# Filler matmuls on the Tensor engine in the layer-0 modulation, pool and LayerNorm stretch, with one column sum issued in two parts

A Trainium2 kernel in raw Bass, reviewed for correctness before it was run.

## The reference

~~~python
import jax, jax.numpy as jnp
from jax import lax
import numpy as np
D_MODEL = 1024
BATCH = 1
SEQ = 512
DEPTH = 2
DEC_BATCH = 1
DEC_SEQ = 32
PAST_LEN = 1024
CHUNK = 64
N_EVEN = (DEPTH + 1) // 2
N_ODD = DEPTH // 2
D_A = D_MODEL // 2
D_B = D_MODEL // 2
CONV_A_WIDTH = 31
POOL_WINDOWS = (2, 4, 8, 16)
N_POOL_GROUPS = len(POOL_WINDOWS)
D_POOL_GROUP = D_B // N_POOL_GROUPS
POOL_BUF = max(POOL_WINDOWS) - 1
D_IN_EVEN = 2 * D_A + D_B
D_C = D_MODEL
CONV_C_WIDTH = 3
PEER_HEADS = 8
PEER_NKEYS = 128
PEER_EXPERTS = PEER_NKEYS * PEER_NKEYS
PEER_TOPK = 16
PEER_DQ = 256
PEER_DHALF = PEER_DQ // 2
PEER_BLOCK = 128
N_MOD = 6
EPS = 1e-6
kernel_name = 'hybrid_conv_pool_peer_stream_step'
def rmsnorm(x, g):
    xf = x.astype(jnp.float32)
    y = xf * lax.rsqrt(jnp.mean(xf * xf, axis=-1, keepdims=True) + EPS)
    return (y * g.astype(jnp.float32)).astype(x.dtype)
def layernorm(x, g, b):
    xf = x.astype(jnp.float32)
    mu = jnp.mean(xf, axis=-1, keepdims=True)
    var = jnp.mean(jnp.square(xf - mu), axis=-1, keepdims=True)
    y = (xf - mu) * lax.rsqrt(var + EPS)
    return (y * g.astype(jnp.float32) + b.astype(jnp.float32)).astype(x.dtype)
def depthwise_causal_conv(ext, w):
    c = ext.shape[-1]
    return lax.conv_general_dilated(ext, w[:, None, :].astype(ext.dtype), window_strides=(1,),
                                    padding='VALID', dimension_numbers=('NWC', 'WIO', 'NWC'),
                                    feature_group_count=c)
def multiscale_pool(ext, pos0, t):
    p = POOL_BUF
    xf = ext.astype(jnp.float32)
    cs = jnp.concatenate([jnp.zeros_like(xf[:, :1]), jnp.cumsum(xf, axis=1)], axis=1)
    pos = pos0 + jnp.arange(t)
    outs = []
    for gi, w in enumerate(POOL_WINDOWS):
        sl = slice(gi * D_POOL_GROUP, (gi + 1) * D_POOL_GROUP)
        s = cs[:, p + 1:p + 1 + t, sl] - cs[:, p + 1 - w:p + 1 - w + t, sl]
        cnt = jnp.minimum(w, pos + 1).astype(jnp.float32)
        outs.append(s / cnt[None, :, None])
    return jnp.concatenate(outs, axis=-1).astype(ext.dtype)
def mix_even(h, prev_a, prev_b, pos0, w_in, dw_a, db_a, ln_g, ln_b, w_pool, pool_scale, w_out):
    bsz, t, _ = h.shape
    p = h @ w_in
    a_lin, a_gate, b_in = p[..., :D_A], p[..., D_A:2 * D_A], p[..., 2 * D_A:]
    a = a_lin * jax.nn.sigmoid(a_gate)
    ext_a = jnp.concatenate([prev_a, a], axis=1)
    a_conv = depthwise_causal_conv(ext_a, dw_a) + db_a
    a_out = jax.nn.silu(layernorm(a_conv, ln_g, ln_b))
    ext_b = jnp.concatenate([prev_b, b_in], axis=1)
    pooled = (multiscale_pool(ext_b, pos0, t) - b_in).reshape(bsz, t, N_POOL_GROUPS, D_POOL_GROUP)
    b_out = jnp.einsum('btgc,gcd->btgd', pooled, w_pool).reshape(bsz, t, D_B) * pool_scale
    y = jnp.concatenate([a_out, b_out], axis=-1) @ w_out
    return y, ext_a[:, -(CONV_A_WIDTH - 1):], ext_b[:, -POOL_BUF:]
def mix_odd(h, prev_c, w_in, dw_c, w_out):
    p = h @ w_in
    bg, cg, xt = p[..., :D_C], p[..., D_C:2 * D_C], p[..., 2 * D_C:]
    ext = jnp.concatenate([prev_c, cg * xt], axis=1)
    y = (bg * depthwise_causal_conv(ext, dw_c)) @ w_out
    return y, ext[:, -(CONV_C_WIDTH - 1):]
def peer(h, wq, k1, k2, u, v):
    bsz, t, d = h.shape
    m = bsz * t
    pad = (-m) % PEER_BLOCK
    blocks = jnp.pad(h.reshape(m, d), ((0, pad), (0, 0))).reshape(-1, PEER_BLOCK, d)
    def block_fn(hb):
        q = (hb @ wq).reshape(PEER_BLOCK, PEER_HEADS, PEER_DQ)
        s1 = jnp.einsum('phd,hkd->phk', q[..., :PEER_DHALF], k1)
        s2 = jnp.einsum('phd,hkd->phk', q[..., PEER_DHALF:], k2)
        v1, i1 = lax.top_k(s1, PEER_TOPK)
        v2, i2 = lax.top_k(s2, PEER_TOPK)
        cand = (v1[..., :, None] + v2[..., None, :]).reshape(PEER_BLOCK, PEER_HEADS, PEER_TOPK * PEER_TOPK)
        cidx = (i1[..., :, None] * PEER_NKEYS + i2[..., None, :]).reshape(PEER_BLOCK, PEER_HEADS, PEER_TOPK * PEER_TOPK)
        sc, sel = lax.top_k(cand, PEER_TOPK)
        eidx = jnp.take_along_axis(cidx, sel, axis=-1)
        g = jax.nn.softmax(sc.astype(jnp.float32), axis=-1).astype(hb.dtype)
        act = jax.nn.gelu(jnp.einsum('phkd,pd->phk', u[eidx], hb))
        return jnp.einsum('phk,phkd->pd', g * act, v[eidx])
    out = lax.map(block_fn, blocks).reshape(-1, d)[:m]
    return out.reshape(bsz, t, d)
def run_trunk(x, c, prev_a, prev_b, prev_c, pos0, norm_mix_g, norm_ffn_g, w_ada, b_ada,
              w_in_even, dw_a, db_a, ln_a_g, ln_a_b, w_pool, pool_scale, w_out_even,
              w_in_odd, dw_c, w_out_odd, peer_wq, peer_k1, peer_k2, peer_u, peer_v, final_g):
    new_a, new_b, new_c = [], [], []
    c_act = jax.nn.silu(c)
    for l in range(DEPTH):
        mod = c_act @ w_ada[l] + b_ada[l]
        sh1, sc1, g1, sh2, sc2, g2 = [mm[:, None, :] for mm in jnp.split(mod, N_MOD, axis=-1)]
        h = rmsnorm(x, norm_mix_g[l]) * (1 + sc1) + sh1
        i = l // 2
        if l % 2 == 0:
            y, sa, sb = mix_even(h, prev_a[i], prev_b[i], pos0, w_in_even[i], dw_a[i], db_a[i],
                                 ln_a_g[i], ln_a_b[i], w_pool[i], pool_scale[i], w_out_even[i])
            new_a.append(sa)
            new_b.append(sb)
        else:
            y, scc = mix_odd(h, prev_c[i], w_in_odd[i], dw_c[i], w_out_odd[i])
            new_c.append(scc)
        x = x + g1 * y
        h = rmsnorm(x, norm_ffn_g[l]) * (1 + sc2) + sh2
        x = x + g2 * peer(h, peer_wq[l], peer_k1[l], peer_k2[l], peer_u[l], peer_v[l])
    return rmsnorm(x, final_g), jnp.stack(new_a), jnp.stack(new_b), jnp.stack(new_c)
def setup_inputs(seed: int = 0) -> dict:
    key = jax.random.key(seed)
    ks = jax.random.split(key, 32)
    f32 = jnp.float32
    def nrm(k, shape, scale):
        return jax.random.normal(k, shape, f32) * scale
    return {
        'x_prompt': nrm(ks[0], (BATCH, SEQ, D_MODEL), 1.0),
        'x_sample': nrm(ks[1], (DEC_BATCH, DEC_SEQ, D_MODEL), 1.0),
        'state_conv_a': nrm(ks[2], (N_EVEN, DEC_BATCH, CONV_A_WIDTH - 1, D_A), 0.5),
        'state_pool_b': nrm(ks[3], (N_EVEN, DEC_BATCH, POOL_BUF, D_B), 0.5),
        'state_conv_c': nrm(ks[4], (N_ODD, DEC_BATCH, CONV_C_WIDTH - 1, D_C), 0.5),
        'c_prompt': nrm(ks[5], (BATCH, D_MODEL), 1.0),
        'c_sample': nrm(ks[6], (DEC_BATCH, D_MODEL), 1.0),
        'norm_mix_g': 1.0 + nrm(ks[7], (DEPTH, D_MODEL), 0.05),
        'norm_ffn_g': 1.0 + nrm(ks[8], (DEPTH, D_MODEL), 0.05),
        'w_ada': nrm(ks[9], (DEPTH, D_MODEL, N_MOD * D_MODEL), 0.5 * D_MODEL ** -0.5),
        'b_ada': nrm(ks[10], (DEPTH, N_MOD * D_MODEL), 0.02),
        'w_in_even': nrm(ks[11], (N_EVEN, D_MODEL, D_IN_EVEN), D_MODEL ** -0.5),
        'dw_a': nrm(ks[12], (N_EVEN, CONV_A_WIDTH, D_A), CONV_A_WIDTH ** -0.5),
        'db_a': nrm(ks[13], (N_EVEN, D_A), 0.02),
        'ln_a_g': 1.0 + nrm(ks[14], (N_EVEN, D_A), 0.05),
        'ln_a_b': nrm(ks[15], (N_EVEN, D_A), 0.02),
        'w_pool': nrm(ks[16], (N_EVEN, N_POOL_GROUPS, D_POOL_GROUP, D_POOL_GROUP), D_POOL_GROUP ** -0.5),
        'pool_scale': 1.0 + nrm(ks[17], (N_EVEN, D_B), 0.1),
        'w_out_even': nrm(ks[18], (N_EVEN, D_A + D_B, D_MODEL), (D_A + D_B) ** -0.5),
        'w_in_odd': nrm(ks[19], (N_ODD, D_MODEL, 3 * D_C), D_MODEL ** -0.5),
        'dw_c': nrm(ks[20], (N_ODD, CONV_C_WIDTH, D_C), CONV_C_WIDTH ** -0.5),
        'w_out_odd': nrm(ks[21], (N_ODD, D_C, D_MODEL), D_C ** -0.5),
        'peer_wq': nrm(ks[22], (DEPTH, D_MODEL, PEER_HEADS * PEER_DQ), D_MODEL ** -0.5),
        'peer_k1': nrm(ks[23], (DEPTH, PEER_HEADS, PEER_NKEYS, PEER_DHALF), PEER_DHALF ** -0.5),
        'peer_k2': nrm(ks[24], (DEPTH, PEER_HEADS, PEER_NKEYS, PEER_DHALF), PEER_DHALF ** -0.5),
        'peer_u': nrm(ks[25], (DEPTH, PEER_EXPERTS, D_MODEL), D_MODEL ** -0.5),
        'peer_v': nrm(ks[26], (DEPTH, PEER_EXPERTS, D_MODEL), PEER_HEADS ** -0.5),
        'final_g': 1.0 + nrm(ks[27], (D_MODEL,), 0.05),
    }
def reference(x_prompt, x_sample, state_conv_a, state_pool_b, state_conv_c, c_prompt, c_sample,
              norm_mix_g, norm_ffn_g, w_ada, b_ada, w_in_even, dw_a, db_a, ln_a_g, ln_a_b,
              w_pool, pool_scale, w_out_even, w_in_odd, dw_c, w_out_odd,
              peer_wq, peer_k1, peer_k2, peer_u, peer_v, final_g):
    bp = x_prompt.shape[0]
    dt = x_prompt.dtype
    zero_a = jnp.zeros((N_EVEN, bp, CONV_A_WIDTH - 1, D_A), dt)
    zero_b = jnp.zeros((N_EVEN, bp, POOL_BUF, D_B), dt)
    zero_c = jnp.zeros((N_ODD, bp, CONV_C_WIDTH - 1, D_C), dt)
    y_prompt, pa_a, pa_b, pa_c = run_trunk(
        x_prompt, c_prompt, zero_a, zero_b, zero_c, 0, norm_mix_g, norm_ffn_g, w_ada, b_ada,
        w_in_even, dw_a, db_a, ln_a_g, ln_a_b, w_pool, pool_scale, w_out_even,
        w_in_odd, dw_c, w_out_odd, peer_wq, peer_k1, peer_k2, peer_u, peer_v, final_g)
    y_sample, sa_a, sa_b, sa_c = run_trunk(
        x_sample, c_sample, state_conv_a, state_pool_b, state_conv_c, PAST_LEN, norm_mix_g, norm_ffn_g,
        w_ada, b_ada, w_in_even, dw_a, db_a, ln_a_g, ln_a_b, w_pool, pool_scale, w_out_even,
        w_in_odd, dw_c, w_out_odd, peer_wq, peer_k1, peer_k2, peer_u, peer_v, final_g)
    return (y_prompt, y_sample, pa_a, pa_b, pa_c, sa_a, sa_b, sa_c)
_drawn_inputs = setup_inputs
def setup_inputs(seed=0):
    import zlib
    import numpy as np
    out = dict(_drawn_inputs(seed))
    spreads = {}
    factors = {'state_pool_b': 4.306,
     'db_a': 6.307,
     'ln_a_g': 4.324,
     'ln_a_b': 7.647,
     'norm_ffn_g': 3.044}
    for name, (base, spread) in spreads.items():
        noise = np.random.default_rng([zlib.crc32(name.encode()), seed]).standard_normal(out[name].shape)
        drawn = base * np.exp(spread * noise) if base else spread * noise
        out[name] = __import__('jax').numpy.asarray(drawn.astype(out[name].dtype))
    for name, factor in factors.items():
        out[name] = (out[name] * factor).astype(out[name].dtype)
    return out
~~~

## The kernel before

This version passed the check below.

Parts that the change does not touch are left out, as marked.

~~~python
from contextlib import ExitStack, contextmanager
import numpy as np
import concourse.bass as bass
from concourse import mybir
ALU = mybir.AluOpType
ACT = mybir.ActivationFunctionType
AX = mybir.AxisListType
F32 = mybir.dt.float32
F16 = mybir.dt.float16
U32 = mybir.dt.uint32
P = 128
D = 1024
KD = D // P
LAYERS = 2
NP_, NS_ = 512, 32
T = NP_ + NS_
HALF = T // 2
DA = 512
KA = DA // P
WA, WC = 31, 3
WINDOWS = (2, 4, 8, 16)
PB = max(WINDOWS) - 1
HEADS, NKEYS, TOPK = 8, 128, 16
NQ = 2 * HEADS
EPS = 1e-6
NEG = float(np.float32(-3.0e38))
SLOT = 4096
RING = 4
PAIRS = 4
U_SCALE, W_SCALE = 32.0, 16.0
GROUPS = NKEYS // 4
BODIES = GROUPS // 2
AHEAD = GROUPS
SUB = 8
BATCH = 2 * SUB
QBUF = 4
SAMPLE = 4
ROUTE = (SAMPLE, 0, 1, 2, 3)
SPAN = {SAMPLE: 4, 0: 7, 1: 7, 2: 6, 3: 6}
TILE_BATCHES = {t: (NS_ if t == SAMPLE else P) // BATCH for t in ROUTE}
NBATCH = sum(TILE_BATCHES.values())
ADA_SLOTS, IN_SLOTS, OUT_SLOTS, Q_SLOTS = 12, (3, 6), 2, 4
BEFORE = ((5, 4), (5 + GROUPS + 6, 4 + GROUPS + 6))
EARLY = 4
FIRST_SLOTS = (0, 2, 1, 3)
TURNS = 2 * ADA_SLOTS // 4 + 1
SOLO = 7
WARM = 18
LEAD = (0, 1, 2, 4, 5)
BETWEEN = (3, 6, 7, 8, 9, 10, 11)
FREE_FROM, LAST_FREE = 9, 14
CORNER = max(WINDOWS)
ODD_ORDER = (2, 3, 4, 5, 0, 1)
EA_PAD, EB_PAD, EC_PAD = WA - 1, PB, WC - 1
EA_W, EB_W, EC_W = T + 2 * EA_PAD, T + 2 * EB_PAD, T + 2 * EC_PAD
VECTORS = [("norm_mix_g", LAYERS * KD), ("norm_ffn_g", LAYERS * KD), ("b_ada", LAYERS * 6 * KD), ("db_a", KA),
           ("ln_a_g", KA), ("ln_a_b", KA), ("pool_scale", KA), ("final_g", KD), ("dw_a", KA * WA),
           ("dw_c", KD * WC), ("c", KD * 2)]
VEC_AT = {}
VEC_N = 0
# ... lines 61 to 77 left out
def loop(eng, times, *steps):
    with eng.Fori(0, times) as turn:
# ... lines 80 to 83 left out
        for (c, per), start in zip(steps, starts):
            c.turns.pop()
            assert c.n - start == per, (c.n - start, per)
            c.n = start + per * times
# ... lines 88 to 124 left out
BLOCK_AT, GATE_AT, TURN_AT, U_USES = _u_phase()
FIRST_BATCH = {}
for _t in ROUTE:
    FIRST_BATCH[_t] = sum(TILE_BATCHES[x] for x in ROUTE[:ROUTE.index(_t)])
TURN_NO = {_t: ROUTE.index(_t) + 1 for _t in ROUTE}
# ... lines 130 to 141 left out
QUERY_AT, SCORE_AT = _query_phase()
def place(u):
    return u % (PAIRS - 1) if u < FIRST_USES else u % PAIRS
def ada_group(s):
    return (s % 2, s // 2, 2) if s < EARLY else (s // 4 + 1, s % 4, 4)
def rows_by(turn):
    return 2 * (turn + 1) if turn < 2 else 4 * turn
def ada_buffer(s):
    if s < EARLY:
        return FIRST_SLOTS.index(s), None
    i = s - EARLY
    if i in (2, 3):
        return 2 + i, None
# ... lines 155 to 159 left out
CHUNK_AT = {c: 1 + n for n, c in enumerate(LEAD + BETWEEN)}
POOL_AT = 1 + len(CHUNK_AT)
FIRST_USES = POOL_AT + KA
# ... lines 163 to 184 left out
RESIDUAL, Q_ACT, U_USE, U_ACT = _schedule()
def build(nc, xT, vectors, state_a, state_b, state_c, w_pool, keys, whole_w, split_w, U, V,
          out_y, out_ap, out_as, out_bp, out_bs, out_cp, out_cs, gates_dram, act_dram, x_dram):
    with ExitStack() as ctx:
        def sb(name, shape, dt=F32):
            return ctx.enter_context(nc.sbuf_tensor(name, shape, dt))
        def sem(name):
            return ctx.enter_context(nc.semaphore(name))
        X = sb("X", [P, KD, T])
        H = sb("H", [P, KD, T])
        ACCF = sb("ACC", [P, KD * T])
        ACC = ACCF[:, :].rearrange("p (k t) -> p k t", k=KD)
# ... lines 197 to 200 left out
        wpool = sb("wpool", [P, KA, P])
        ones = sb("ones", [P, P])
        ident = sb("ident", [P, P])
        iota = sb("iota", [P, TOPK])
# ... lines 205 to 210 left out
        def part(at, *shape, dt=F32):
# ... lines 212 to 214 left out
            if dt is not F32:
                v = v.bitcast(dt)
            names = "abcd"[:len(shape)]
            if len(shape) > 1:
                sizes = {k: s for k, s in zip(names, shape)}
                v = v.rearrange(f"p ({' '.join(names)}) -> p {' '.join(names)}", **sizes)
# ... lines 221 to 230 left out
        EA = part(0, KA, EA_W)
        EB = part(2416, KA, EB_W)
        CONV = part(4712, KA, EB_W)
        YC = part(7008, KA, T)
        SQ = part(9184, KA, T)
        SG = part(11360, 2, T)
        PT = part(12448, 2, KA, EB_W)
        ada_at = [part(7008, SLOT), part(12448, SLOT), ring[:, 1, :], ring[:, 3, :],
                  H[:, :, :].rearrange("p k t -> p (k t)")[:, 0:SLOT], ring[:, 1, :], ring[:, 0, :]]
        BG = part(0, KD, T)
        EC = part(4352, KD, EC_W)
        YO = part(13120, KD, EC_W)
        S = part(0, 4, NQ, NKEYS)
        S5 = part(8192, 4, NKEYS)
        QT = part(8704, QBUF, T)
        ZT = part(8704 + QBUF * T, 4, NKEYS)
        QS = part(8704 + QBUF * T + 4 * NKEYS, NQ, NS_)
# ... lines 248 to 251 left out
        CAND = part(0, HEADS, TOPK * TOPK)
        ZAP = part(2048, HEADS, TOPK * TOPK)
        PICK = part(4096, P, TOPK)
        PLACE = part(6144, 2, P, dt=U32)
        PLF = part(6400, 2, P)
        HOT = arena[:, 8704:14848].bitcast(F16).rearrange("p (s a b n w) -> p s a b n w", s=2, a=3, b=SUB, n=P)
        E2, G1 = HOT[:, :, 0, :, :, :], HOT[:, :, 1:3, :, :, :]
        IT = arena[:, 17024:17152].bitcast(F16).rearrange("p (j t) -> p j t", j=2)
        GS = arena[:, 17152:17280].bitcast(F16).rearrange("p (s t) -> p s t", s=2)
        GT = part(17280, P)
        small = stat[:, :, :].rearrange("p a t -> p (a t)")
        IF = small[:, 0:256].rearrange("p (h j k) -> p h j k", h=HEADS, j=2)
        C8 = small[:, 256:384].rearrange("p (h k) -> p h k", h=HEADS)
        ZS = small[:, 384:392]
        RZ = small[:, 392:400]
        GG = small[:, 400:528].rearrange("p (h k) -> p h k", h=HEADS)
        P8 = small[:, 528:656].bitcast(U32).rearrange("p (h k) -> p h k", h=HEADS)
        KEYS = small[:, 656:912].rearrange("p (j n) -> p j n", j=2)
        stage = ACCF[:, 0:4096].rearrange("p (s g t e) -> p s g t e", s=2, g=BODIES, t=BATCH)
        HM = [a.bitcast(F16).rearrange("p (s k t) -> p s k t", s=2, k=KD) for a in (ACCF[:, :], part(8768, KD * T))]
        H16 = X[:, :, :].rearrange("p k t -> p (k t)").bitcast(F16).rearrange("p (k b s t) -> p k b s t", k=KD, b=2, s=2)
        ahead = H[:, :, :].rearrange("p (a j) t -> p a j t", a=2)
        AB = part(0, 2, 4, T)
        GB = arena[:, 4352:4352 + 2 * T * 8]
        WT = part(13056, 2 * 4 * T).bitcast(F16).rearrange("p (g s j t) -> p g s j t", g=2, s=2, j=4)
        raw = [ring[:, i, :] for i in range(2)]
        parts = [ring[:, 2 + i, :].bitcast(F16).rearrange("p (s n) -> p s n", s=2) for i in range(2)]
        PS = ctx.enter_context(nc.psum_tensor("PS", [P, PAIRS, 1024], F32))
        vec_in, x_in, state_in, pool_in, keys_in = (sem(x) for x in "vec_in x_in state_in pool_in keys_in".split())
        mm_done = sem("mm_done")
        act_read = sem("act_read")
        dve_read = sem("dve_read")
        consts_made, pads_made, c_in = sem("consts_made"), sem("pads_made"), sem("c_in")
        ada_in = [sem(f"ada_in{i}") for i in range(7)]
        early_high, early_split = sem("early_high"), sem("early_split")
        rows_done, rows_read, turn_done, turn_read = (sem(x) for x in "rows_done rows_read turn_done turn_read".split())
        pooled, z_made, z_high = sem("pooled"), sem("z_made"), sem("z_high")
        c_sigmoid, cact_ready, mod_ready = sem("c_sigmoid"), sem("cact_ready"), sem("mod_ready")
        x_ready, sq_ready, std_ready, xn_ready, h_ready = (sem(x) for x in "x_ready sq_ready std_ready xn_ready h_ready".split())
        glu_ready, conv_ready, centered, ln_sig, z_ready = (
            sem(x) for x in "glu_ready conv_ready centered ln_sig z_ready".split())
        shifted, exped, gates_ready = sem("shifted"), sem("exped"), sem("gates_ready")
        hot_ready, keys_found = sem("hot_ready"), sem("keys_found")
# ... lines 295 to 307 left out
        SEG = ((0, NP_, 0), (NP_, T, 1))
        mod_at = {"sh1": 0, "sc1": 1, "g1": 2, "sh2": 3, "sc2": 4, "g2": 5}
        CONSTS = 5
        COLS = (slice(0, HALF), slice(HALF, T))
        HALF_SEG = (((0, HALF, 0),), ((HALF, NP_, 0), (NP_, T, 1)))
        PIECES = tuple((h, a, b, s) for h in range(2) for a, b, s in HALF_SEG[h])
        PASSES = ((0, 0), (0, 1), (1, 0))
        def ps(u, n=T):
            return PS[:, place(u), 0:n]
        def ps_halves(u):
            return PS[:, place(u), :].rearrange("p (b c) -> p b c", b=2)[:, :, 0:HALF]
        def ps_piece(u, h, a, b):
            return ps_halves(u)[:, h, a - h * HALF:b - h * HALF]
        block = ctx.enter_context(nc.Block())
        @block.sync
        def _(sp):
# ... lines 324 to 338 left out
            for l in range(LAYERS):
                if l == 0:
# ... lines 341 to 345 left out
                    load_raw(1, split_w[1], None)
                    load_ada(EARLY)
                    load_ada(EARLY + 1)
                    load_raw(0, split_w[2], 1)
                    sp.wait_ge(hm_split, KD)
                    load_ada(EARLY + 2)
                    sp.wait_ge(split[1], 1)
                    for s in range(EARLY + 3, EARLY + LAST_FREE):
                        if s == EARLY + FREE_FROM:
                            sp.wait_ge(split[0], 2)
                        load_ada(s)
                    sp.wait_ge(rows_done, 15 + 1)
                    load_raw(1, whole_w[2 * ADA_SLOTS + 1], None)
                    load_ada(EARLY + LAST_FREE)
                    sp.wait_ge(rows_done, 17 + 1)
                    load_raw(0, whole_w[2 * ADA_SLOTS], None)
                    for s in range(EARLY + LAST_FREE + 1, 2 * ADA_SLOTS):
                        load_ada(s)
                    for lane in range(2):
# ... lines 365 to 421 left out
                for lane in range(2):
                    sp.wait_ge(act_stored[lane], 16 * (l + 1) * BODIES)
                sp.wait_ge(mm_done, U_USE[l] + U_USES)
                sp.dma_start(X[:, :, :].rearrange("p k t -> p (k t)"), x_dram).then_inc(x_back, 16)
                def next_g(body):
# ... lines 427 to 453 left out
        def _(pe):
            w, wts, lanes = Walk(), Count(2), (Count(), Count())
            last = [None] * PAIRS
            ada_arrived = [0] * 7
            def begin(reader):
# ... lines 459 to 469 left out
            def from_turn_before(reader):
                count = w.act if reader == "act" else w.dve
                for i in range(PAIRS):
                    last[(w.use.n + i) % PAIRS] = (reader, count.at(i - PAIRS + 1))
            def project(u, i, h, ks, start, stop, ready=None):
                for k in ks:
# ... lines 476 to 493 left out
            def project_chunk(l, lane, c):
                u = begin("act" if l == 0 or KD <= c < 2 * KD else "dve")
                chunk_part(u, l, lane, c, range(KD)).then_inc(mm_done, 1)
            def split_ready(lane):
                lanes[lane].n += 1
                pe.wait_ge(split[lane], lanes[lane].at())
            def column_sums(u, src, ks, chunks, semaphore, value, gap=0):
                for k in ks:
                    pe.wait_ge(semaphore, value + k)
                    for a, b, s in SEG:
                        mm = pe.matmul(ps(u)[:, a:b], ones[:, :], src[:, k, a + s * gap:b + s * gap],
                                       start=(k == 0), stop=(k == chunks - 1))
                return mm
            def half_sums(norm, h, u):
                chunks = KD if norm % 2 else 2
                for k in range(chunks):
                    if norm % 2 == 0:
                        pe.wait_ge(squares_added, norm + h + 1)
                    elif k % 2 == 0:
                        pe.wait_ge(half_sq, 4 * (2 * norm + h) + k // 2 + 1)
                    mm = pe.matmul(ps_halves(u)[:, 0, :], ones[:, :], H[:, k, COLS[h]], start=(k == 0), stop=(k == chunks - 1))
                mm.then_inc(mm_done, 1)
            def second_half(l):
                for i in range(4):
                    project(begin("dve"), i, 1, range(KD), True, True).then_inc(mm_done, 1)
                    if i == 0:
                        half_sums(2 * l, 0, begin("dve"))
            def ada_rows(s):
                b, r, n = ada_group(s)
                i, _ = ada_buffer(s)
                ada_arrived[i] += 1
                if r == 0 and b:
                    pe.wait_ge(rows_read, b)
                pe.wait_ge(ada_in[i], 16 * ada_arrived[i])
                for k in range(KD):
                    at = k % 4 * 32
                    mm = pe.matmul(PS[at:at + 32, PAIRS - 1, 0:512], cact[:, k, 6 - 2 * r:38 - 2 * r],
                                   ada_at[i][:, k * 512:(k + 1) * 512], start=(r == 0 and k < 4), stop=(r == n - 1 and k >= 4))
                mm.then_inc(rows_done, 1)
            def ada_turn(b):
                if b:
                    pe.wait_ge(turn_read, b)
                pe.wait_ge(rows_read, b + 1)
                for m in range(4):
                    mm = pe.matmul(PS[:, PAIRS - 1, 512 + 8 * m:520 + 8 * m], mod_rows[:, b % 2, m * P:(m + 1) * P], pick_row,
                                   start=True, stop=True)
                mm.then_inc(turn_done, 1)
            def pool_branch(g):
                u = begin("dve")
                for a, b, s in SEG:
                    o = EB_PAD * (1 + s)
                    mm = pe.matmul(ps(u)[:, a:b], wpool[:, g, :], PT[:, g % 2, g, a + o:b + o], start=True, stop=True)
                mm.then_inc(mm_done, 1)
            def first_pair(norm, i, h, of):
                u = begin("act")
                for k in range(KD):
                    if i == 0:
                        pe.wait_ge(h_split, (2 * norm + h) * KD + k + 1)
                    for c in range(2):
                        at = k * 512 + (2 * i + c) * P
                        for n, (pw, ph) in enumerate(PASSES):
                            mm = pe.matmul(ps_halves(u)[:, c, :], parts[0][:, pw, at:at + P], of(ph, k),
                                           start=(k == n == 0), stop=(k == KD - 1 and n == 2))
                mm.then_inc(mm_done, 1)
            def first_slot(norm, of):
                split_ready(0)
                for i, h in ((0, 0), (1, 0), (0, 1), (1, 1)):
                    first_pair(norm, i, h, lambda ph, k: of(h, ph, k))
                    if (i, h) == (0, 0):
                        half_sums(norm, 1, begin("dve"))
            def queries(l):
                first_slot(2 * l, lambda h, ph, k: H16[:, k, h, ph, :])
                pe.wait_ge(keys_in, 16 * (l + 1))
                for c in range(2):
                    scores(l, c)
                for c in range(4, NQ):
                    lane = c // 4 % 2
                    if c % 4 == 0:
                        split_ready(lane)
                    u = begin("act")
                    for k in range(KD):
                        for n, (pw, ph) in enumerate(PASSES):
                            for half in range(2):
                                mm = pe.matmul(ps_halves(u)[:, half, :], parts[lane][:, pw, k * 512 + c % 4 * P:k * 512 + (c % 4 + 1) * P],
                                               H16[:, k, half, ph, :], start=(k == n == 0), stop=(k == KD - 1 and n == 2))
                    mm.then_inc(mm_done, 1)
                    scores(l, c - 2)
                for c in range(NQ - 2, NQ):
                    scores(l, c)
                sample_scores(l)
            def scores(l, c):
                u = begin("act")
                pe.wait_ge(act_read, Q_ACT[l] + QUERY_AT[c] + 1)
                for t in range(4):
                    mm = pe.matmul(PS[:, place(u), t * P:(t + 1) * P], QT[:, c % QBUF, t * P:(t + 1) * P], keyT[:, c, :],
                                   start=True, stop=True)
                mm.then_inc(mm_done, 1)
            def sample_scores(l):
                u = begin("act")
                pe.wait_ge(act_read, Q_ACT[l] + QUERY_AT[NQ - 1] + 1)
                for x in range(4):
                    for g in range(4):
                        c, at = 4 * g + x, g * NS_
                        mm = pe.matmul(PS[at:at + NS_, place(u), x * NKEYS:(x + 1) * NKEYS], QS[:, c, :], keyT[:, c, :],
                                       start=True, stop=True)
                mm.then_inc(mm_done, 1)
            def u_block(lane, j):
                u = begin("act")
                for k in range(KD):
                    for n, (pu, ph) in enumerate(PASSES):
                        for half in range(2):
                            mm = pe.matmul(ps_halves(u)[:, half, :], parts[lane][:, pu, k * 512 + j * P:k * 512 + (j + 1) * P],
                                           H16[:, k, half, ph, :],
                                           start=(k == n == 0), stop=(k == KD - 1 and n == 2))
                mm.then_inc(mm_done, 1)
            def turn_picks(n, sample):
                u = begin("act")
                pe.wait_ge(keys_found, n)
                pe.wait_ge(gates_ready, n)
                if sample:
                    for g in range(4):
                        at = g * NS_
                        for j in range(2):
                            pe.matmul(PS[at:at + NS_, place(u), j * P:j * P + NS_], KEYS[:, j, 0:NS_], ident[:, at:at + NS_],
                                      start=True, stop=True)
                        mm = pe.matmul(PS[at:at + NS_, place(u), 2 * P:2 * P + NS_], GG[:, 0:2, :].rearrange("p h k -> p (h k)"),
                                       ident[:, at:at + NS_], start=True, stop=True)
                else:
                    for j in range(2):
                        pe.transpose(ps(u)[:, j * P:(j + 1) * P], KEYS[:, j, :], ident[:, :])
                    mm = pe.transpose(ps(u)[:, 2 * P:3 * P], GG.rearrange("p h k -> p (h k)"), ident[:, :])
                mm.then_inc(mm_done, 1)
            def gate_step(buf, half):
                u = begin("act")
                for i in range(SUB):
                    b, e = 4 * half + i // 2, i % 2
                    for n in range(2):
                        mm = pe.matmul(ps(u, 1024)[:, i * P:(i + 1) * P], E2[:, buf, b, :, e], G1[:, buf, n, b, :, e],
                                       start=(n == 0), stop=(n == 1))
                mm.then_inc(mm_done, 1)
            def v_group(lane, grp):
                pe.wait_ge(split[lane], lanes[lane].at(1))
                for c in range(KD):
                    u = begin("dve")
                    for j in range(4):
                        if c == 0:
                            pe.wait_ge(w_ready, wts.at(j + 1))
                        for n, (pv, pw) in enumerate(PASSES):
                            for half in range(2):
                                mm = pe.matmul(ps_halves(u)[:, half, :], parts[lane][:, pv, j * D + c * P:j * D + (c + 1) * P],
                                               WT[:, grp, pw, j, half * HALF:(half + 1) * HALF],
                                               start=(j == n == 0), stop=(j == 3 and n == 2))
                    mm.then_inc(mm_done, 1)
                wts.n += 4
                lanes[lane].n += 1
            def last_v_group(l):
                split_ready(1)
                def pair(u, i, h):
                    for j in range(4):
                        if i == h == 0:
                            pe.wait_ge(w_ready, wts.at(j + 1))
                        for c in range(2):
                            at = j * D + (2 * i + c) * P
                            for n, (pv, pw) in enumerate(PASSES):
                                mm = pe.matmul(ps_halves(u)[:, c, :], parts[1][:, pv, at:at + P], WT[:, 1, pw, j, COLS[h]],
                                               start=(j == n == 0), stop=(j == 3 and n == 2))
                    mm.then_inc(mm_done, 1)
                for i in range(4):
                    pair(begin("dve"), i, 0)
                pair(begin("dve"), 0, 1)
                half_sums(2 * l + 1, 0, begin("dve"))
                for i in range(1, 3):
                    pair(begin("dve"), i, 1)
                pair(begin("dve"), 3, 1)
                if l + 1 == LAYERS:
                    half_sums(2 * l + 1, 1, begin("dve"))
                wts.n += 4
            for l in range(LAYERS):
                if l == 0:
                    pe.wait_ge(consts_made, 1)
                    for _ in range(WARM):
                        pe.matmul(PS[:, PAIRS - 1, 0:P], ones[:, :], ones[:, :], start=True, stop=True)
                    pe.wait_ge(consts_made, CONSTS)
                    pe.wait_ge(cact_ready, 3)
                    column_sums(begin("dve"), H, range(KD), KD, sq_ready, 1).then_inc(mm_done, 1)
                    for s in FIRST_SLOTS[0:2]:
                        ada_rows(s)
                    ada_turn(0)
                    ada_rows(FIRST_SLOTS[2])
                    lead = [begin("act") for _ in LEAD[0:3]]
                    pe.wait_ge(early_split, 1)
                    chunk_part(lead[0], 0, 0, LEAD[0], range(KD // 2), lambda k: pe.wait_ge(hm_split, k + 1))
                    ada_rows(FIRST_SLOTS[3])
                    chunk_part(lead[1], 0, 0, LEAD[1], range(KD // 2))
                    ada_turn(1)
                    chunk_part(lead[2], 0, 0, LEAD[2], range(KD // 2))
                    split_ready(0)
                    for u, c in zip(lead, LEAD):
                        chunk_part(u, 0, 0, c, range(KD // 2, KD), lambda k: pe.wait_ge(hm_split, k + 1)).then_inc(mm_done, 1)
                    split_ready(1)
                    for c in LEAD[3:]:
                        project_chunk(0, 1, c)
                    for n, c in enumerate(BETWEEN):
                        ada_rows(EARLY + 2 * n)
                        ada_rows(EARLY + 2 * n + 1)
                        if c == 8:
                            split_ready(0)
                        project_chunk(0, c // 4 % 2, c)
                        if n % 2:
                            ada_turn(n // 2 + 2)
                    for s in range(EARLY + 2 * len(BETWEEN), 20):
                        ada_rows(s)
                    ada_rows(20)
                    ada_turn(5)
                    pe.wait_ge(pool_in, 16)
                    pe.wait_ge(pooled, 1)
                    for g in range(KA - 1):
                        pool_branch(g)
                    ada_rows(21)
                    pool_branch(KA - 1)
                    ada_rows(22)
                    ada_rows(23)
                    ada_turn(6)
                    u_sum, u_sq, u0, u1 = (begin("dve") for _ in range(4))
                    column_sums(u_sum, CONV, range(KA), KA, conv_ready, 1, EA_PAD).then_inc(mm_done, 1)
                    column_sums(u_sq, SQ, range(KA), KA, sq_ready, KD + 1).then_inc(mm_done, 1)
                    pe.wait_ge(turn_read, TURNS)
                    split_ready(0)
                    pe.wait_ge(dve_read, 1 + KA)
                    project(u0, 0, 0, range(KA, KD), True, False)
                    project(u1, 1, 0, range(KA, KD), True, False)
                    split_ready(1)
                    u2 = begin("dve")
                    project(u2, 2, 0, range(KA, KD), True, False)
                    u3 = begin("dve")
                    project(u3, 3, 0, range(KA, KD), True, False)
                    for i, u in enumerate((u0, u1, u2, u3)):
                        project(u, i, 0, range(KA), False, True, lambda k: pe.wait_ge(z_ready, k + 1)).then_inc(mm_done, 1)
                else:
                    first_slot(1, lambda h, ph, k: HM[1][:, ph, k, COLS[h]])
                    for i, slot in enumerate(ODD_ORDER):
                        if i:
                            split_ready(i % 2)
                            for c in range(4 * slot, 4 * slot + 4):
                                project_chunk(1, i % 2, c)
                    for i in range(4):
                        if i % 2 == 0:
                            split_ready(i // 2)
                        project(begin("dve"), i, 0, range(KD), True, True,
                                lambda k: pe.wait_ge(z_ready, KA + k + 1)).then_inc(mm_done, 1)
                second_half(l)
                queries(l)
                m = 0
                for tile in ROUTE:
                    for i in range(SPAN[tile]):
                        lane = m % 2
                        pe.wait_ge(split[lane], lanes[lane].at(1))
                        for j in range(4):
                            u_block(lane, j)
                            if j == 0 and i == turn_group(tile):
                                turn_picks(l * len(ROUTE) + TURN_NO[tile], tile == SAMPLE)
                            for s in gate_steps(tile, i, j):
                                if s % 2 == 0:
                                    pe.wait_ge(hot_ready, l * NBATCH + FIRST_BATCH[tile] + s // 2 + 1)
                                gate_step((FIRST_BATCH[tile] + s // 2) % 2, s % 2)
                        lanes[lane].n += 1
                        m += 1
                for m in range(GROUPS - 2, GROUPS):
                    lane = m % 2
                    pe.wait_ge(split[lane], lanes[lane].at(1))
# ... lines 764 to 775 left out
        def _(act):
            w, lanes = Walk(), (Count(), Count())
            def next_use():
                act.wait_ge(mm_done, w.use.at(1))
                return w.take("act")
            def squares(src, dst, chunks, semaphore, value):
# ... lines 782 to 804 left out
            def high(lane, scale):
                lanes[lane].n += 1
                act.wait_ge(raw_in[lane], lanes[lane].at() * 16)
                act.wait_ge(mm_done, w.use.at())
                act.activation(parts[lane][:, 0, :], raw[lane], ACT.Copy, scale=scale).then_inc(high_made[lane], 1)
            def store_state(dst, src):
                act.dma_start(dst, src).then_inc(state_out, 16)
            act.dma_start(EA[:, :, EA_PAD + NP_:2 * EA_PAD + NP_], state_a).then_inc(state_in, 16)
            act.dma_start(EB[:, :, EB_PAD + NP_:2 * EB_PAD + NP_], state_b).then_inc(state_in, 16)
            act.dma_start(wpool[:, :, :], w_pool).then_inc(pool_in, 16)
# ... lines 815 to 817 left out
            def take_rows(b):
                act.wait_ge(rows_done, rows_by(b))
                act.copy(mod_rows[:, b % 2, :], PS[:, PAIRS - 1, 0:512]).then_inc(rows_read, 1)
            def take_turn(b):
                act.wait_ge(turn_done, b + 1)
                if b < 2:
                    act.copy(mod[:, 0, 0:16, :].rearrange("p (r h m) s -> p m r h s", r=2, h=2)[:, :, :, b, :],
                             PS[:, PAIRS - 1, 512:544].rearrange("p (m r s) -> p m r s", m=4, r=4)[:, :, 0:2, :]).then_inc(turn_read, 1)
                    return
                l, at = (b - 1) // 3, (b - 1) % 3 * 16
                act.copy(mod[:, l, at:at + 16, :].rearrange("p (r m) s -> p m r s", r=4),
                         PS[:, PAIRS - 1, 512:544].rearrange("p (m r s) -> p m r s", m=4, r=4)).then_inc(turn_read, 1)
            def take_chunk(c):
                u = next_use()
                g = c % 4
                if 4 <= c < 8:
# ... lines 834 to 837 left out
                    return
                dst, pad = (EA, EA_PAD) if c < 4 else (EB, EB_PAD)
                for h, a, b, s in PIECES:
                    ins = act.activation(dst[:, g, a + pad * (1 + s):b + pad * (1 + s)], ps_piece(u, h, a, b), ACT.Copy,
                                         scale=1.0 / U_SCALE)
                ins.then_inc(act_read, 1)
            def take_pool(g):
                act.wait_ge(mm_done, w.use.at(1))
                u = w.take("dve")
                act.activation(Z16[:, 0, KA + g, :], ps(u), ACT.Identity, scale=vecs("pool_scale")[:, g:g + 1]).then_inc(z_high, 1)
# ... lines 848 to 850 left out
            for l in range(LAYERS):
# ... lines 852 to 878 left out
                if l == 0:
                    act.wait_ge(consts_made, CONSTS)
                    act.wait_ge(state_in, 32)
                    for c in LEAD:
                        take_chunk(c)
                    for n, c in enumerate(BETWEEN):
                        if n % 2:
                            take_rows(n // 2 + 2)
# ... lines 887 to 899 left out
                    act.wait_ge(glu_ready, KA)
                    store_state(out_ap, EA[:, :, NP_:NP_ + EA_PAD])
                    store_state(out_as, EA[:, :, EA_W - EA_PAD:EA_W])
                    act.wait_ge(act_read, w.act.at())
                    store_state(out_bp, EB[:, :, NP_:NP_ + EB_PAD])
# ... lines 905 to 968 left out
                def take_scores(c):
                    u = next_use()
                    act.copy(S[:, :, c, :], PS[:, place(u), 0:512].rearrange("p (t n) -> p t n", t=4)).then_inc(act_read, 1)
                take_pair(0, 0)
                modulate_half(2 * l, 1)
# ... lines 974 to 989 left out
                u = next_use()
                act.copy(S5, PS[:, place(u), 0:512].rearrange("p (x n) -> p x n", x=4)).then_inc(act_read, 1)
                def gelu(dst):
                    u = next_use()
# ... lines 994 to 1012 left out
                for tile in ROUTE:
                    for i in range(SPAN[tile]):
                        room(m)
                        for j in range(4):
# ... lines 1017 to 1019 left out
                            if (i, j) == ((1, 0) if tile == SAMPLE else (2, 1)):
                                act.wait_ge(shifted, l * len(ROUTE) + TURN_NO[tile])
                                act.activation(GG, GG, ACT.Exp).then_inc(exped, 1)
                            for s in gate_steps(tile, i, j):
# ... lines 1024 to 1053 left out
        def _(pool):
            steps = 0
            def link(ins):
# ... lines 1057 to 1059 left out
                pool.wait_ge(pool_step, steps)
            pool.memset(ones[:, :], 1.0).then_inc(consts_made, 1)
            link(pool.memset(ident[:, :], 0.0))
            pool.affine_select(out=ident[:, :], in_=ident[:, :], compare_op=ALU.not_equal, fill=1.0, base=0,
                               pattern=[[-1, P]], channel_multiplier=1).then_inc(consts_made, 1)
            pool.iota(iota[:, :], [[1, TOPK]], base=0, channel_multiplier=0,
                      allow_small_or_imprecise_dtypes=True)
            pool.iota(pairs[:, :, :], [[1, P], [0, 2]], base=0, channel_multiplier=0,
                      allow_small_or_imprecise_dtypes=True).then_inc(consts_made, 1)
            for g, wnd in enumerate(WINDOWS):
                pool.memset(inv_count[:, g, wnd - 1:CORNER], 1.0 / wnd)
                for i in range(WINDOWS[g - 1] - 1 if g else 0, wnd - 1):
                    ins = pool.memset(inv_count[:, g:KA, i:i + 1], 1.0 / (i + 1))
            link(ins)
            pool.memset(EA[:, :, 0:EA_PAD], 0.0).then_inc(consts_made, 1)
            pool.memset(EB[:, :, 0:EB_PAD], 0.0).then_inc(consts_made, 1)
            for l in range(LAYERS):
# ... lines 1077 to 1084 left out
        def _(dve):
            w, step, lanes, wf = Walk(), Count(), (Count(), Count()), Count()
            carried = [0]
            def next_use():
                dve.wait_ge(mm_done, w.use.at(1))
                return w.take("dve")
            def link(ins):
# ... lines 1092 to 1162 left out
            def rest_of_mod():
                dve.wait_ge(turn_read, TURNS)
                mod_part(0, 2, 6)
                link(mod_part(1, 0, 6))
# ... lines 1167 to 1171 left out
            for l in range(LAYERS):
                if l == 0:
# ... lines 1174 to 1195 left out
                    norm_part(0)
                    dve.wait_ge(turn_read, 1)
                    first_mod(0)
                    dve.wait_ge(early_high, 1)
# ... lines 1200 to 1204 left out
                    first_low(1).then_inc(split[0], 1)
                    dve.wait_ge(turn_read, 2)
                    first_mod(1)
                    split_part(1)
# ... lines 1209 to 1216 left out
                if l == 0:
# ... lines 1218 to 1246 left out
                    def conv_tap(c, i):
# ... lines 1248 to 1262 left out
                        else:
                            ins.then_inc(conv_ready, 1)
                    for n in range(2 * WA + SOLO):
                        if n < 2 * WA:
# ... lines 1267 to 1280 left out
                        if n == 56:
                            low(0, 1.0)
                    dve.wait_ge(conv_ready, KA)
                    u = next_use()
                    for k in range(KA):
# ... lines 1286 to 1430 left out
                def normalize(tile, n):
                    dve.wait_ge(exped, l * len(ROUTE) + TURN_NO[tile])
                    link(dve.tensor_reduce(ZS[:, 0:n], GG[:, 0:n, :], AX.X, ALU.add))
                    link(dve.reciprocal(RZ[:, 0:n], ZS[:, 0:n]))
                    dve.tensor_tensor(GG[:, 0:n, :], GG[:, 0:n, :], RZ[:, 0:n].unsqueeze(2).to_broadcast([P, n, TOPK]),
                                      ALU.mult).then_inc(gates_ready, 1)
                def hot(tile, b):
                    n = FIRST_BATCH[tile] + b
                    if n >= 2:
                        before = [(t, n - 2 - FIRST_BATCH[t]) for t in ROUTE if 0 <= n - 2 - FIRST_BATCH[t] < TILE_BATCHES[t]][0]
                        dve.wait_ge(mm_done, u_base + GATE_AT[before[0], 2 * before[1] + 1] + 1)
                    buf = n % 2
                    def of(values):
# ... lines 1444 to 1498 left out
                def add_and_prepare(body, lane):
                    done = w.use.at()
                    for c in range(KD):
# ... lines 1502 to 1504 left out
                        if c in (1, 3, 5, 6):
                            j = (1, 3, 5, 6).index(c)
                            if j == 0:
                                dve.wait_ge(act_in[lane], act_turn(body, lane))
                                dve.wait_ge(g_in, (body + (1 - lane)) * 16 + 16 * (l * BODIES + 1))
                                dve.wait_ge(mm_done, done)
                            weigh(AB[:, lane, j, :], gates_of(body + (1 - lane))[:, :, 4 * lane + j], lane, j)
                def add_pair(i, h):
# ... lines 1513 to 1568 left out
def kernel(**inputs):
# ... lines 1570 to 1615 left out
    args = [nc.dram_tensor(k, v.shape, F32, kind="ExternalInput").ap() for k, v in arrays.items()]
    args += [nc.dram_tensor(k, shape, F32, kind="ExternalOutput").ap() for k, shape in outs.items()]
    scratch = {"gates_dram": (P, BODIES, T, 8), "act_dram": (P, AHEAD, 4 * T), "x_dram": (P, KD * T)}
    args += [nc.dram_tensor(k, shape, F32, kind="Internal").ap() for k, shape in scratch.items()]
# ... lines 1620 to 1628 left out
~~~

## The change

The Tensor engine waits for weight loads and for the convolution in the second half of layer 0's mixer, and long gaps let its clock fall back to half rate. The change adds `idle_products`, which multiplies `ones` by `ones` into an unused column range of the last PSUM pair, and places such runs between the late `ada_rows` calls and around the LayerNorm column sums. Each run first waits on `turn_read`, so the bank it writes is no longer being read. The sum over `CONV` is issued as chunks 0 to 2 and then chunk 3, so that filler can run while the last convolution chunk finishes.

~~~diff
--- before.py
+++ after.py
@@ -537,8 +537,12 @@
                 for m in range(4):
                     mm = pe.matmul(PS[:, PAIRS - 1, 512 + 8 * m:520 + 8 * m], mod_rows[:, b % 2, m * P:(m + 1) * P], pick_row,
                                    start=True, stop=True)
                 mm.then_inc(turn_done, 1)
+            def idle_products(n, turns):
+                pe.wait_ge(turn_read, turns)
+                for _ in range(n):
+                    pe.matmul(PS[:, PAIRS - 1, 640:640 + P], ones[:, :], ones[:, :], start=True, stop=True)
             def pool_branch(g):
                 u = begin("dve")
                 for a, b, s in SEG:
                     o = EB_PAD * (1 + s)
@@ -700,10 +704,12 @@
                             split_ready(0)
                         project_chunk(0, c // 4 % 2, c)
                         if n % 2:
                             ada_turn(n // 2 + 2)
-                    for s in range(EARLY + 2 * len(BETWEEN), 20):
-                        ada_rows(s)
+                    ada_rows(18)
+                    idle_products(30, 5)
+                    ada_rows(19)
+                    idle_products(8, 5)
                     ada_rows(20)
                     ada_turn(5)
                     pe.wait_ge(pool_in, 16)
                     pe.wait_ge(pooled, 1)
@@ -711,12 +717,16 @@
                         pool_branch(g)
                     ada_rows(21)
                     pool_branch(KA - 1)
                     ada_rows(22)
+                    idle_products(13, 6)
                     ada_rows(23)
                     ada_turn(6)
                     u_sum, u_sq, u0, u1 = (begin("dve") for _ in range(4))
-                    column_sums(u_sum, CONV, range(KA), KA, conv_ready, 1, EA_PAD).then_inc(mm_done, 1)
+                    column_sums(u_sum, CONV, range(KA - 1), KA, conv_ready, 1, EA_PAD)
+                    idle_products(8, 7)
+                    column_sums(u_sum, CONV, range(KA - 1, KA), KA, conv_ready, 1, EA_PAD).then_inc(mm_done, 1)
+                    idle_products(10, 7)
                     column_sums(u_sq, SQ, range(KA), KA, sq_ready, KD + 1).then_inc(mm_done, 1)
                     pe.wait_ge(turn_read, TURNS)
                     split_ready(0)
                     pe.wait_ge(dve_read, 1 + KA)
~~~

## The check

The check is the build for the chip, then a run in the instruction-level simulator with its race detector on. The run must end, and the outputs must be finite and agree with the reference within bounds. The ways it can end:

A. it passes
B. a data race: two accesses to the same memory (SBUF, PSUM or DRAM) that nothing orders, a PSUM bank conflict among them
C. a semaphore race: a wait that different increments can meet, or an increment or clear that is not ordered with a wait and can change what the wait sees
D. deadlock or hang: instructions wait on each other for ever, whether the build finds the cycle, the simulator stops, or the run times out
E. NaN or inf turns up in an output or on the way
F. wrong values: finite, but they differ from the reference by more than the check allows
G. a read of memory that was never written or still holds another tile's data, or an access out of bounds
H. the build refuses the kernel: no space, an operand or instruction that the hardware rules do not allow, or a check of the builder such as low-precision accumulation
I. the chip stops the program with an error

## The review, before the run

**Where the filler lands.** `PS` is `[P, PAIRS, 1024]` in F32, which is 16 KiB per partition and so all of PSUM. Each pair is two 2 KiB banks. `PS[:, PAIRS - 1, 640:640 + P]` is columns 640 to 767 of pair 3, wholly inside its second bank. `ada_rows` accumulates in columns 0:512, the first bank. `ada_turn` writes 512:544, in the same bank as the filler.

**Accumulation bits.** The filler uses `start=True`, which clears the written bits of the whole second bank on all quadrants (the Trainium skill's PSUM page).
- The open `ada_rows` group (r = 0..3) is in the other bank, so its partial sums survive filler placed after `ada_rows(18)` and `ada_rows(22)`.
- `ada_turn` uses single matmuls with start and stop, so no group is open in the second bank.
- The old code already ran `ada_turn(5)` while the group opened by `ada_rows(20)` was open.

**Bank conflict with ACT's `take_turn`.** This is the main hazard, so each call is counted.
- Turns 2, 3 and 4 are issued at n = 1, 3, 5 of `BETWEEN`. `idle_products(30, 5)` and `(8, 5)` wait for five reads, turns 0 to 4. Turn 5 is issued only after `ada_rows(20)`.
- `idle_products(13, 6)` follows `ada_turn(5)` and waits for its read. Turn 6 comes later.
- `idle_products(8, 7)` and `(10, 7)` follow `ada_turn(6)`. `TURNS` is 2*12//4+1 = 7, so every turn has been read.

ACT's `take_rows(5)` may overlap the second filler run, but it reads 0:512, another bank.

**Pair 3 passes to `u0`.** `FIRST_USES` = 13 + 4 = 17. Thus `u_sum`=17 is pair 1, `u_sq`=18 pair 2, `u0`=19 pair 3 and `u1`=20 pair 0. The filler after `begin` writes pair 3 before `project(u0, ...)` starts there. Both are PE writes in program order, and `u0` opens with start set. The `WARM` matmuls followed by `ada_rows` already rely on this same-engine order. DVE reads `u0` only after a later PE increment of `mm_done`. Uses below 17 go through `u % 3`, so pair 3 had no other reader.

**Split column sum.** `start=(k == 0)` and `stop=(k == chunks - 1)` still use `chunks` = KA. The calls cover k = 0..2 and k = 3 with the same `conv_ready` values 1..4. Only the second call carries `then_inc(mm_done, 1)`, so the count is unchanged. The filler between them is in pair 3 and leaves pair 1's bits alone.

**Semaphore counts.** Filler increments nothing. `rows_done`, `turn_done`, `mm_done` and SP's waits on `rows_done` keep their values. The explicit `ada_rows(18)` and `ada_rows(19)` equal the old `range(18, 20)`. In the code shown, only ACT increments `turn_read`.

**Deadlock.** The new waits are earlier waits on reads that PE already needed, so ACT's order is the least certain part; lines 887 to 899 are hidden.
- Wait 5 would hang only if `take_turn(4)` came after `take_rows(5)`, which needs rows_done 20. The loop handles rows and turns in step, which makes that unlikely.
- Wait 6 would hang only if `take_turn(5)` followed `take_rows(6)`.
- Wait 7 precedes the end of `u_sum`. It would hang only if `take_turn(6)` followed an ACT step needing that sum. `ada_turn(6)` already waits on `rows_read` 7, so `take_rows(6)` must precede any such step, and `take_turn(6)` naturally follows it.

**Operands and values.** `ones` is ready, because PE waited `consts_made` at `CONSTS`. The shape and dtype repeat the `WARM` matmul. The filler's 128.0 values are never read.

Least trusted place: `idle_products(8, 7)` inside the `u_sum` group, because ACT's position for `take_turn(6)` is not shown.

Chances: A 92, B 2, C 1, D 3, E 0, F 1, G 0, H 1, I 0.

Forecast: A.

## The result

The version passed the check. It also gave the right result on a Trainium2 chip.

## An earlier try

An earlier version of this change failed with a data race:

~~~text
PsumBankConflict: PSUM bank conflict (core 0): PE WRITE(PS) and the earlier Activation READ(PS) both use PSUM bank 7, partitions 0-31, and nothing orders them: the earlier instruction is Activation instruction #68 and engine PE is only synchronized with Activation instructions through #64. Two engines may not access one 2048-byte PSUM bank within the same 32-partition quadrant at the same time, reads included and whether or not their bytes overlap (here partitions 0-127 on Activation and 0-127 on PE): the bank is one single-ported RAM per partition and the hardware does not arbitrate. On trn2 the NEFF runs to completion and NRT reports TRAINIUM_NC_ERROR_TYPE_PSUM_COLLISION (NRT_EXEC_COMPLETED_WITH_ERR, code 1004), a colliding read can return corrupted data and a colliding Activation or DVE write is mostly dropped; measured for every pairing of a PE write, an Activation read or write and a DVE read or write in one block, clean across quadrants and across banks. Order the two with a semaphore wait, or put them on different banks. (neuron-cc's scheduler fences such pairs, in a pass concourse does not run; Tile serializes the accesses to each PSUM bank.)
[cut]
~~~

From that version to this one:

~~~diff
--- before.py
+++ after.py
@@ -532,19 +532,20 @@
                 mm.then_inc(rows_done, 1)
             def ada_turn(b):
                 if b:
                     pe.wait_ge(turn_read, b)
                 pe.wait_ge(rows_read, b + 1)
                 for m in range(4):
                     mm = pe.matmul(PS[:, PAIRS - 1, 512 + 8 * m:520 + 8 * m], mod_rows[:, b % 2, m * P:(m + 1) * P], pick_row,
                                    start=True, stop=True)
                 mm.then_inc(turn_done, 1)
-            def idle_products(n):
+            def idle_products(n, turns):
+                pe.wait_ge(turn_read, turns)
                 for _ in range(n):
                     pe.matmul(PS[:, PAIRS - 1, 640:640 + P], ones[:, :], ones[:, :], start=True, stop=True)
             def pool_branch(g):
                 u = begin("dve")
                 for a, b, s in SEG:
                     o = EB_PAD * (1 + s)
                     mm = pe.matmul(ps(u)[:, a:b], wpool[:, g, :], PT[:, g % 2, g, a + o:b + o], start=True, stop=True)
                 mm.then_inc(mm_done, 1)
             def first_pair(norm, i, h, of):
@@ -699,38 +700,38 @@
                     for n, c in enumerate(BETWEEN):
                         ada_rows(EARLY + 2 * n)
                         ada_rows(EARLY + 2 * n + 1)
                         if c == 8:
                             split_ready(0)
                         project_chunk(0, c // 4 % 2, c)
                         if n % 2:
                             ada_turn(n // 2 + 2)
                     ada_rows(18)
-                    idle_products(30)
+                    idle_products(30, 5)
                     ada_rows(19)
-                    idle_products(8)
+                    idle_products(8, 5)
                     ada_rows(20)
                     ada_turn(5)
                     pe.wait_ge(pool_in, 16)
                     pe.wait_ge(pooled, 1)
                     for g in range(KA - 1):
                         pool_branch(g)
                     ada_rows(21)
                     pool_branch(KA - 1)
                     ada_rows(22)
-                    idle_products(13)
+                    idle_products(13, 6)
                     ada_rows(23)
                     ada_turn(6)
                     u_sum, u_sq, u0, u1 = (begin("dve") for _ in range(4))
                     column_sums(u_sum, CONV, range(KA - 1), KA, conv_ready, 1, EA_PAD)
-                    idle_products(8)
+                    idle_products(8, 7)
                     column_sums(u_sum, CONV, range(KA - 1, KA), KA, conv_ready, 1, EA_PAD).then_inc(mm_done, 1)
-                    idle_products(10)
+                    idle_products(10, 7)
                     column_sums(u_sq, SQ, range(KA), KA, sq_ready, KD + 1).then_inc(mm_done, 1)
                     pe.wait_ge(turn_read, TURNS)
                     split_ready(0)
                     pe.wait_ge(dve_read, 1 + KA)
                     project(u0, 0, 0, range(KA, KD), True, False)
                     project(u1, 1, 0, range(KA, KD), True, False)
                     split_ready(1)
                     u2 = begin("dve")
                     project(u2, 2, 0, range(KA, KD), True, False)
~~~

## Which parts matter

Each of these was run through the same check:

- the change without its part at lines 704 to 705 (from `for s in range(EARLY + 2 * len(BETWEEN), 20):`) of the kernel before: passed the check
- the change without its part at lines 718 to 718 (from `column_sums(u_sum, CONV, range(KA), KA, conv_ready, 1, EA_PAD).then_in`) of the kernel before: passed the check

## Why

**The bank shared with Activation.** `PS[:, PAIRS - 1, 640:640 + P]` lies in the second half of pair 3, which is bank 7 of the eight. `ada_turn` writes columns 512:544 of that bank, and `take_turn` copies them out on Activation. The earlier try had the same filler without a wait, and the tool stopped it on bank 7 with a PE write against an Activation read. The fix changed only `idle_products` and its calls: it now takes `turns` and begins with `pe.wait_ge(turn_read, turns)`. That version passed, so these waits decide the result.

**The wait values.** `turn_read` counts finished reads, so turns 0 to b need the value b + 1.
- When the runs of 30 and 8 are issued, the last turn issued is 4, from `ada_turn(n // 2 + 2)` at n = 5. Both wait for 5.
- The run of 13 follows `ada_turn(5)` and waits for 6.
- The last two follow `ada_turn(6)` and wait for 7, which is `TURNS`.

PE already had these waits, but too late. `ada_turn(5)` holds the wait for 5, `ada_turn(6)` the wait for 6, and `pe.wait_ge(turn_read, TURNS)` comes after both column sums. No other line shown orders the filler after the latest copy. In particular, the wait on `rows_read` in `ada_rows(16)` proves that the bank 6 copy of group 4 is finished, not that `take_turn(4)` is.

**A value one off (not run).** One lower at the run of 30 or at the run of 8 after `ada_turn(6)` leaves the latest `take_turn` unordered by any line shown, the kind of fault the earlier try met. The run of 8 after `ada_rows(19)` and the run of 10 follow a wait for the same value, so one lower there leaves the order as it is. One higher at the run of 30 would hang. In PE's code that run stands before `ada_turn(5)`. The sixth read is `take_turn(5)`, which waits for `turn_done` 6, and `ada_turn(5)` makes that increment. PE would wait for Activation, and Activation for a later PE instruction.

**Open sums.** Slots 16 to 19 form row group 5 and slots 20 to 23 group 6, so the filler after `ada_rows(18)` and after `ada_rows(22)` runs inside an open sum. Those sums are in columns 0:512, bank 6. A `start=True` matmul clears written bits over its own 2 KiB bank only (the Trainium skill, "PSUM — Partial Sum Buffer"). On the chip, the same filler placed in 0:512 would lose the partial sum: `ada_rows(19)` would add to the filler's product in the filler's columns and overwrite in the rest of the bank (not run).

**Use of pair 3 by the schedule.** `FIRST_USES` is 13 + 4 = 17, and earlier uses are placed modulo 3. `u_sum`, `u_sq` and `u0` are uses 17, 18 and 19, in pairs 1, 2 and 3. The filler reaches pair 3 before `project(u0, ...)`, whose first matmul starts a fresh sum on the same engine.

**The split sum.** Both calls keep `chunks` = KA, so `start` falls on k = 0 and `stop` on k = 3. The waits on `conv_ready` stay 1 to 4, and only the second call increments `mm_done`. An increment on both would shift every later `mm_done` count (not run).

**The runs with a part left out.** Undoing the part at lines 704 to 705, or the part at line 718, passed in each case. Neither group of fillers is needed for the correctness of the other. These runs do not isolate a wait.

**Not settled.** The report does not name which filler call met which `take_turn`. Activation's order around `take_turn(4)` to `take_turn(6)` is partly in omitted lines; that no run hung shows only that it suits these waits. No timing is shown.

## On a chip

The chip run gave the right result, so the pass carried over for that run. Whether the filler keeps the array at its full clock is left open: the Trainium skill, "TensorE: Matmul & The Clock Gate", describes the gate, but nothing shown measures this kernel's time.

## The review in hindsight

The forecast was right. The deciding step was the count under "Bank conflict with ACT's `take_turn`", which set each call's wait against the last turn issued before it; the earlier try shows that this was the exact hazard. The review also treated the waits as a possible hang, and tested each by asking which Activation step would have to come first.

Its statement that these are "earlier waits on reads that PE already needed" names what changed: PE already waited for these values, and only their place was new. The least trusted place it named rested on Activation's order in omitted lines, and it said so. No flaw that bears on the result appears. Its "would hang only if" clauses for waits 5 and 6 each name one Activation step, though any step ahead of that `take_turn` that needs later PE work would block it too. It could have added that without the new waits no printed line orders the filler after the latest copy, which would have put the weight on the wait rather than on the column range.

## What to carry to other kernels

Filler matmuls whose result nobody reads still write a PSUM bank. Ask which other engines read or write any column of that bank before the filler and which do so next. Find a wait on the earlier access before the filler, not after it, and check that the next access waits for PE work that comes after the filler. Disjoint columns do not help, as the earlier try shows. Then count the wait value against the producers already issued at that point, since a value whose producer comes later in the same engine's code cannot be reached.
